# A change to a kernel

A Trainium2 kernel in raw Bass. Each change is traced through the code before it is run; then its result is given, and at the end why.

## The inputs

From the reference program:

~~~python
D_MODEL = 1024
BATCH = 1
SEQ = 1024
DEPTH = 1
D_MIX = D_MODEL
CONV_GROUPS = 4
CONV_WIDTH = D_MIX // 4
CONV_K = 3
SB_HEADS = 6
SB_HEAD_DIM = 64
SB_WIDTH = SB_HEADS * SB_HEAD_DIM
SB_BLOCK = 128
GLA_HEADS = 4
GLA_WIDTH = D_MIX - CONV_WIDTH - SB_WIDTH
GLA_DV = GLA_WIDTH // GLA_HEADS
GLA_DK = GLA_DV // 2
GLA_KEY_WIDTH = GLA_HEADS * GLA_DK
GLA_GATE_RANK = 16
GLA_GATE_NORM = 16.0
GLA_CHUNK = 64
PROJ_SIZES = (CONV_WIDTH, CONV_WIDTH, CONV_WIDTH,
              SB_WIDTH, SB_WIDTH, SB_WIDTH,
              GLA_KEY_WIDTH, GLA_KEY_WIDTH, GLA_WIDTH, GLA_WIDTH, GLA_GATE_RANK)
D_PROJ = 3 * CONV_WIDTH + 3 * SB_WIDTH + 2 * GLA_KEY_WIDTH + 2 * GLA_WIDTH + GLA_GATE_RANK
N_EXPERTS = 16
N_GROUPS = 4
EXPERTS_PER_GROUP = N_EXPERTS // N_GROUPS
TOP_K = 2
D_EXPERT = 512
ALPHA = (2 * DEPTH) ** 0.25
BETA = (8 * DEPTH) ** -0.25
LN_EPS = 1e-5
RMS_EPS = 1e-6
kernel_name = "hybrid_conv_sb_gla_grouped_moe_deepnorm"
_drawn_inputs = setup_inputs
def setup_inputs(seed: int = 0) -> dict:
    key = jax.random.key(seed)
    ks = jax.random.split(key, 20)
    f32 = jnp.float32
    nrm = lambda k, shape, s: jax.random.normal(k, shape, f32) * s
    x = nrm(ks[0], (BATCH, SEQ, D_MODEL), 1.0)
    w_in = nrm(ks[1], (DEPTH, D_MODEL, D_PROJ), D_MODEL ** -0.5)
    conv_w = nrm(ks[2], (DEPTH, CONV_K, CONV_WIDTH), CONV_K ** -0.5)
    conv_b = nrm(ks[3], (DEPTH, CONV_WIDTH), 0.01)
    gla_w_gate2 = nrm(ks[4], (DEPTH, GLA_GATE_RANK, GLA_KEY_WIDTH), GLA_GATE_RANK ** -0.5)
    gla_b_gate = nrm(ks[5], (DEPTH, GLA_KEY_WIDTH), 0.01)
    gla_norm_w = 1.0 + nrm(ks[6], (DEPTH, GLA_DV), 0.01)
    w_out = nrm(ks[7], (DEPTH, D_MIX, D_MODEL), D_MIX ** -0.5 * BETA)
    ln1_g = 1.0 + nrm(ks[8], (DEPTH, D_MODEL), 0.01)
    ln1_b = nrm(ks[9], (DEPTH, D_MODEL), 0.01)
    router_w = nrm(ks[10], (D_MODEL, N_EXPERTS), D_MODEL ** -0.5)
    router_bias = nrm(ks[11], (N_EXPERTS,), 0.01)
    w1 = nrm(ks[12], (DEPTH, N_EXPERTS, D_MODEL, D_EXPERT), D_MODEL ** -0.5)
    w3 = nrm(ks[13], (DEPTH, N_EXPERTS, D_MODEL, D_EXPERT), D_MODEL ** -0.5)
    w2 = nrm(ks[14], (DEPTH, N_EXPERTS, D_EXPERT, D_MODEL), D_EXPERT ** -0.5 * BETA)
    ln2_g = 1.0 + nrm(ks[15], (DEPTH, D_MODEL), 0.01)
    ln2_b = nrm(ks[16], (DEPTH, D_MODEL), 0.01)
    return {"x": x, "w_in": w_in, "conv_w": conv_w, "conv_b": conv_b,
            "gla_w_gate2": gla_w_gate2, "gla_b_gate": gla_b_gate, "gla_norm_w": gla_norm_w,
            "w_out": w_out, "ln1_g": ln1_g, "ln1_b": ln1_b,
            "router_w": router_w, "router_bias": router_bias,
            "w1": w1, "w3": w3, "w2": w2, "ln2_g": ln2_g, "ln2_b": ln2_b}
def setup_inputs(seed=0):
    import zlib
    import numpy as np
    out = dict(_drawn_inputs(seed))
    spreads = {}
    factors = {'conv_b': 6.544, 'gla_b_gate': 7.431, 'gla_norm_w': 5.377, 'ln2_g': 5.728, 'ln2_b': 5.715}
    for name, (base, spread) in spreads.items():
        noise = np.random.default_rng([zlib.crc32(name.encode()), seed]).standard_normal(out[name].shape)
        drawn = base * np.exp(spread * noise) if base else spread * noise
        out[name] = __import__('jax').numpy.asarray(drawn.astype(out[name].dtype))
    for name, factor in factors.items():
        out[name] = (out[name] * factor).astype(out[name].dtype)
    return out
~~~

## The kernel

This version passes the check below. Parts that the changes do not touch are left out, as marked.

~~~python
import math
import concourse.bass as bass
from concourse import mybir
from contextlib import ExitStack
F32, F32R, BF16 = mybir.dt.float32, mybir.dt.float32r, mybir.dt.bfloat16
I32, U32 = mybir.dt.int32, mybir.dt.uint32
ALU = mybir.AluOpType
ACT = mybir.ActivationFunctionType
AX = mybir.AxisListType
P = 128
D = 1024
T = 1024
NT = T // P
NK = D // P
# ... lines 15 to 21 left out
OFF = {}
# ... lines 23 to 75 left out
NE, NGRP = 16, 4
EPG = NE // NGRP
DE = 512
NF = DE // P
TW = 160
TR = TW - P
NQ = P // TR
DQ = D // NQ
NXR = 3
# ... lines 85 to 91 stand in the diff
    ctx = ExitStack()
    with ctx:
        base = 16512
        def at(name, offset, shape, dt=F32):
            return nc.alloc_sbuf_tensor_at(name, shape, dt, offset=base + offset)
        def sem(name):
            return ctx.enter_context(nc.semaphore(name))
        K = 1024
        xT_hi = at("xT_hi", 0, [P, NK, T], F32R)
        xT_lo = at("xT_lo", 32 * K, [P, NK, T], F32R)
        w_raw = at("w_raw", 64 * K, [P, 2, D])
# ... lines 103 to 114 left out
        R = 148 * K
# ... lines 116 to 132 left out
        ident = at("ident", C0, [P, P])
# ... lines 134 to 144 left out
        pp = [ctx.enter_context(nc.psum_tensor(f"bank{i}", [P, 512], F32)) for i in range(2)]
        pz = [ctx.enter_context(nc.psum_tensor(f"pz{i}", [P, 1024], F32)) for i in range(2)]
        pa_ = ctx.enter_context(nc.psum_tensor("bank6", [P, 512], F32))
        po = ctx.enter_context(nc.psum_tensor("bank7", [P, 512], F32))
# ... lines 149 to 168 left out
        def small(name, shape, dt=F32):
            place[0] += -place[0] % 32
            t = at(name, place[0], shape, dt)
            place[0] += math.prod(shape[1:]) * SMALL[dt]
            return t
# ... lines 174 to 177 left out
        tokg = small("tokg", [P, 2, NT, 2], U32)
        rows_u = small("rows_u", [P, 2, NT], U32)
# ... lines 180 to 185 left out
        zidl = at("zidl", C0 + 4224, [MAXPASS * NE, TW, 2], U32)
        trib = small("trib", [P, P], BF16)
        oneb = small("oneb", [P, P], BF16)
# ... lines 189 to 195 stand in the diff
        cmv = small("cmv", [P, NT, 2])
        crs = small("crs", [P, NT, 2])
# ... lines 198 to 202 left out
        firstA = small("firstA", [P, 2], U32)
        firstB = small("firstB", [P, 2], U32)
        M = 96 * K
        assert place[0] <= R + 53 * K
        rt = lambda n, o, s, dt=F32: at(n, M + o, s, dt)
# ... lines 208 to 226 left out
        oneh = rt("oneh", 24 * K, [P, 2, NT, TW], BF16)
        er = at("er", R, [P, NPIECE, D])
        eh = at("eh", 0, [P, NPIECE, D], F32R)
# ... lines 230 to 253 stand in the diff
                 "z_ps sig_ok scan_ok a_ok aT_ps aT_ev o_done o_ev conv_ok ggs_ok").split()
# ... lines 255 to 261 stand in the diff
        S = {n: sem(n) for n in names}
        block = ctx.enter_context(nc.Block())
# ... lines 264 to 270 left out
        def bank_of(f):
            return pp[0 if f >= FILL_F0 else f % 2][:, :]
# ... lines 273 to 277 left out
        w1v = I["w1"][0].rearrange("e (k p) f -> p e k f", p=P)
        w3v = I["w3"][0].rearrange("e (k p) f -> p e k f", p=P)
        w2v = I["w2"][0].rearrange("e (f p) d -> p e f d", p=P)
        def load_expert(sp, j, e, first=False):
            b = NE * j + e
# ... lines 283 to 294 stand in the diff
            eng.wait_ge(S["route_ok"], 3)
            n = eng.value_load(npi[0:1, 0:1], min_val=1, max_val=MAXPASS)
# ... lines 297 to 300 left out
        def experts_of(eng, j, block):
            block(NE * j, True)
# ... lines 303 to 313 stand in the diff
            dve.wait_ge(S[src], n)
            for h in range(2):
# ... lines 316 to 319 left out
            dve.tensor_scalar(rst[:, 0:1], bna[:, 1:2], LN_EPS, None, ALU.add).then_inc(S[done], 1)
        @block.sync
        def _(sp):
# ... lines 323 to 337 left out
            for n in range(2, 6):
                kind, hp = T_FIRST[n]
                src = OFF["g_q"] if kind == "gq" else OFF["g_k"]
# ... lines 341 to 347 left out
            for rows in (x1_dram, sum_dram):
                for r, n in ((T, P), (T + P, TR)):
                    sp.dma_start(rows[r:r + n, :].rearrange("r (c k) -> r c k", k=GLA_C),
                                 zeros[0:n, :].unsqueeze(1).to_broadcast([n, D // GLA_C, GLA_C])).then_inc(S["zrow_in"], 16)
# ... lines 352 to 360 left out
            def store_x1(i):
                for rows in (x1_dram, sum_dram):
                    sp.dma_start(rows[i * P:(i + 1) * P, :], x1[:, i % 2, :]).then_inc(S[f"x1_st{i % 2}"], 16)
            sp.wait_ge(S["wo_lo_ok"], NK)
# ... lines 365 to 400 left out
        def _(pool):
# ... lines 402 to 438 left out
            for g in range(NQ):
                pool.wait_ge(S["tokc_ok"], 12 + g)
                pool.memset(quad[g * TR:(g + 1) * TR, :], float(g)).then_inc(S["tokc_ok"], 1)
            pool.wait_ge(S["tokc_ok"], 12 + NQ)
# ... lines 443 to 453 left out
            for b in range(2):
                pool.wait_ge(S["first_ok"], 2 * b + 2)
                if b:
                    scatter(0)
                    pool.wait_ge(S["xtr_ps"], NXR * b)
                for buf, src, ids in ((xgA, x1_dram, firstA), (xgB, x1_quarters, firstB)):
                    pool.indirect_dma_start(buf[:, :], None, src, bass.IndirectOffsetOnAxis(ids[:, b:b + 1], 0)).then_inc(S["xg_in"], 16)
# ... lines 461 to 463 left out
            def load_index(b):
                pool.wait_ge(S["xg_in"], 32 * b)
                pool.sem_inc(S["pool_go"], 1)
                pool.dma_start(idxA[:, :], idl_dram[bass.ds(b * TW, P), :]).then_inc(S["idx_in"], 16)
                for g in range(NQ):
                    pool.dma_start(idxB[g * TR:(g + 1) * TR, :], idl_dram[bass.ds(b * TW + P, TR), :]).then_inc(S["idx_in"], 16)
            def gather(b):
                pool.wait_ge(S["idx_in"], 16 * (1 + NQ) * (b - 1))
                pool.sem_inc(S["pool_go"], 1)
                pool.tensor_scalar(idxQ[:, :], idxB[:, 0:1], float(NQ), quad[:, 0:1], ALU.mult, ALU.add).then_inc(S["idxq_ok"], 1)
                pool.wait_ge(S["idxq_ok"], b - 1)
                pool.wait_ge(S["xtr_ps"], NXR * b)
                pool.sem_inc(S["pool_go"], 1)
                pool.indirect_dma_start(xgA[:, :], None, x1_dram, bass.IndirectOffsetOnAxis(idxA[:, 0:1], 0)).then_inc(S["xg_in"], 16)
                pool.indirect_dma_start(xgB[:, :], None, x1_quarters, bass.IndirectOffsetOnAxis(idxQ[:, 0:1], 0)).then_inc(S["xg_in"], 16)
            def load_slots(b):
                if not first_block(b):
# ... lines 481 to 504 stand in the diff
                    for b in range(2):
                        load_index(NE * j + b)
# ... lines 507 to 525 left out
            for i in range(NT - 1):
                pool.wait_ge(S["cnorm_ok"], i + 1)
                pool.tensor_tensor(cx[:, i, :], cx[:, i, :], lnq[:, 1, :], ALU.add).then_inc(S["cfin_ok"], 1)
        def mm3(pe, dst, k_first, k_last, lhs, rhs, ks):
            for k in ks:
                lh, ll = lhs(k)
                rh, rl = rhs(k)
                pe.matmul(dst, lh, rh, start=(k == k_first), stop=False)
                pe.matmul(dst, lh, rl, start=False, stop=False)
                last = pe.matmul(dst, ll, rh, start=False, stop=(k == k_last))
            return last
# ... lines 537 to 539 left out
        def _(pe):
# ... lines 541 to 570 left out
            def x_transposes(i):
                pe.wait_ge(S[f"x_in{i}"], 16)
                for half in range(2):
                    c = 2 * i + half
                    if c >= 4:
                        pe.wait_ge(S["xt_lo"], c - 3)
                    for j in range(4):
                        k = 4 * half + j
                        last = pe.transpose(xt_bank[c % 4][:, j * P:(j + 1) * P], x_row[:, i, k * P:(k + 1) * P], ident[:, :])
                    last.then_inc(S["xt_ps"], 1)
# ... lines 581 to 759 left out
            pe.wait_ge(S["tokc_ok"], 13 + NQ)
# ... lines 761 to 769 left out
            for b in range(2):
                pe.wait_ge(S["oneh_ok"], b + 1)
                for i in range(NT):
                    pe.matmul(sids_bank[b][0], oneh[:, b, i, 0:P], idb[:, :, i], start=(i == 0), stop=(i == NT - 1), skip_group_check=True)
                for i in range(NT):
                    for g in range(NQ):
                        last = pe.matmul(sids_bank[b][1][g * TR:(g + 1) * TR, :], oneh[:, b, i, P:TW], idb[:, :, i],
                                         start=(i == 0), stop=(i == NT - 1), skip_group_check=True)
                last.then_inc(S["sids_ps"], 1)
# ... lines 779 to 834 stand in the diff
            if n < CHUNK_N0:
                return T_FILLS.index((n, 1)) + 1
# ... lines 837 to 845 left out
        def _(act):
# ... lines 847 to 860 left out
            def split_hi(n):
# ... lines 862 to 866 left out
                act.activation(hi[:, s, :], raw_chunk(n), ACT.Copy).then_inc(S["w_hi_ok"], 1)
            def evac(f, dst, scale=1.0, cols=512):
                act.wait_ge(S["proj_ps"], f + 1)
                act.activation(dst, bank_of(f)[:, 0:cols], ACT.Copy, scale=scale).then_inc(S["proj_ev"], 1)
            def x_hi_of(i):
                for half in range(2):
                    act.wait_ge(S["xt_ps"], 2 * i + half + 1)
                    act.activation(xT_hi[:, 4 * half:4 * half + 4, i * P:(i + 1) * P],
                                   xt_bank[(2 * i + half) % 4].rearrange("p (k t) -> p k t", k=4), ACT.Copy).then_inc(S["xt_hi"], 1)
# ... lines 876 to 881 left out
            for f, (n, half) in enumerate(T_FILLS):
# ... lines 883 to 889 left out
                dst = {"gq": gq[:, j, hsl], "gk": gk[:, j, hsl], "sq": qk0[:, 0, hsl], "sk": qk0[:, 1, hsl]}[kind]
# ... lines 891 to 962 left out
            def heads_out(n):
                p, i = PAIRS[n]
                act.wait_ge(S["o_done"], n + 1)
                act.activation(mix[:, 2 + p, i * P:(i + 1) * P], po[:, 0:P], ACT.Copy).then_inc(S["o_ev"], 1)
            def evac_fill(f):
                kind, j = FILL[f // 2]
                hsl = slice((f % 2) * 512, (f % 2) * 512 + 512)
                if kind in ("sq", "sk"):
                    dst = qk_of(j)[:, 0 if kind == "sq" else 1, hsl]
                    if j == 2:
                        act.wait_ge(S["z_ps"], NT)
                else:
                    dst = conv_in[:, {"cc": 0, "ch": 1, "cb": 2}[kind], hsl]
# ... lines 976 to 978 left out
            def split_wo_hi(k):
# ... lines 980 to 982 left out
                act.activation(wo_hi[:, k, :], wo_raw[k % 4], ACT.Copy).then_inc(S["wo_hi_ok"], 1)
# ... lines 984 to 1001 left out
            def mix_hi(i):
# ... lines 1003 to 1008 left out
                act.activation(mixh[:, i % 2, :, :], mix[:, :, i * P:(i + 1) * P], ACT.Copy).then_inc(S["mixh_ok"], 1)
            mix_hi(0)
            for k in range(2, NK):
# ... lines 1012 to 1016 left out
            act.dma_start(rw[:, :, :], I["router_w"].rearrange("(k p) e -> p k e", p=P)).then_inc(S["lnp_in"], 16)
            act.dma_start(rb[:, :], I["router_bias"].partition_broadcast(P)).then_inc(S["lnp_in"], 16)
# ... lines 1019 to 1025 stand in the diff
                    mix_hi(i + 1)
                if i == NT + 1:
                    act.wait_ge(S["ob_ps"], 2 * NT)
                    for p in range(4):
                        piece_hi(0, p)
                if i >= 2:
# ... lines 1032 to 1034 left out
                    act.activation(x1T[:, :, :], pz[1][:, :].rearrange("p (k t) -> p k t", k=NK), ACT.Copy).then_inc(S["x1t_ev"], 1)
                if i < NT:
                    act.wait_ge(S["bn_ok"], 4 * i + 4)
                    act.activation(rst[:, 0:1], rst[:, 0:1], ACT.Ln).then_inc(S["lrs_ok"], 1)
                    act.wait_ge(S["lrs_ok"], 2 * i + 1)
                    act.activation(rst[:, 1:2], rst[:, 0:1], ACT.Exp, scale=-0.5).then_inc(S["lrs_ok"], 1)
            for p in range(4, AHEAD):
# ... lines 1042 to 1104 stand in the diff
            act.wait_ge(S["lnq_in"], 32)
            act.activation(pz[0][:, :], lnq[:, 0, :], ACT.Copy).then_inc(S["lnq_ok"], 1)
            for i in range(NT):
# ... lines 1108 to 1110 left out
                act.activation(crs[:, i, 0:1], crs[:, i, 1:2], ACT.Exp, scale=-0.5).then_inc(S["clr_ok"], 1)
                act.wait_ge(S["clr_ok"], 2 * i + 2)
                act.wait_ge(S["cgain_ok"], i + 1)
                act.activation(cx[:, i, :], cx[:, i, :], ACT.Copy, scale=crs[:, i, 0:1]).then_inc(S["cnorm_ok"], 1)
        @block.vector
        def _(dve):
# ... lines 1117 to 1121 left out
            for i in range(NT):
# ... lines 1123 to 1127 left out
                for half in range(2):
                    c = 2 * i + half
                    dve.wait_ge(S["xt_hi"], c + 1)
                    dve.tensor_tensor(xT_lo[:, 4 * half:4 * half + 4, ts], xt_bank[c % 4].rearrange("p (k t) -> p k t", k=4),
                                      xT_hi[:, 4 * half:4 * half + 4, ts].bitcast(F32), ALU.subtract).then_inc(S["xt_lo"], 1)
# ... lines 1133 to 1135 left out
            for hp in range(2):
                if hp == 1:
                    dve.wait_ge(S["dec_ok"], 1)
                for half in range(2):
                    dve.wait_ge(S["gate_ps"], 2 * hp + half + 1)
                    dve.tensor_scalar(tA[:, half * 512:half * 512 + 512], gate_bank[2 * hp + half], bg[:, hp:hp + 1], -1.0,
                                      ALU.add, ALU.mult).then_inc(S["n_ok"], 1)
# ... lines 1143 to 1147 left out
                for c in range(T // GLA_C):
                    cs = slice(c * GLA_C, (c + 1) * GLA_C)
                    dve.tensor_tensor_scan(tA[:, cs], tB[:, cs], zeros[:, :], 0.0, ALU.add, ALU.add).then_inc(S["cs_ok"], 1)
                dve.wait_ge(S["gate_ps"], 4)
                dve.wait_ge(S["gexp_ok"], 3 * hp + 1)
                dve.tensor_tensor(gq[:, hp, :], gq[:, hp, :], tB[:, :], ALU.mult).then_inc(S["gmul_ok"], 1)
                dve.wait_ge(S["gexp_ok"], 3 * hp + 2)
                dve.tensor_tensor(kin[:, hp, :], gk[:, hp, :], tC[:, :], ALU.mult).then_inc(S["gmul_ok"], 1)
# ... lines 1156 to 1231 left out
            def weights_of(n, h):
# ... lines 1233 to 1238 left out
                dve.tensor_tensor(Bs[:, n % 2, h, 0:W - 1], Bs[:, n % 2, h, 0:W - 1], Qs[:, h, 1:W], ALU.mult).then_inc(S["a_ok"], 1)
            def split_wo_lo(k):
                dve.wait_ge(S["wo_hi_ok"], k + 1)
                dve.tensor_tensor(wo_lo[:, k, :], wo_raw[k % 4], wo_hi[:, k, :].bitcast(F32), ALU.subtract).then_inc(S["wo_lo_ok"], 1)
# ... lines 1243 to 1262 left out
            for i in range(NT):
# ... lines 1264 to 1270 left out
                for half in range(2):
                    hsl = slice(half * 512, half * 512 + 512)
                    dve.wait_ge(S["ob_ps"], 2 * i + half + 1)
                    dve.scalar_tensor_tensor(x1[:, s, hsl], xres[:, s, hsl], ALPHA, ob[s][half], ALU.mult, ALU.add).then_inc(S["res_ok"], 1)
                norm_stats(dve, x1, s, "res_ok", 2 * i + 2, "bn_ok", i, "lrs_ok")
                dve.wait_ge(S["lrs_ok"], 2 * i + 2)
                dve.tensor_scalar(x1[:, s, :], x1[:, s, :], bna[:, 0:1], rst[:, 1:2], ALU.subtract, ALU.mult).then_inc(S["x1_ok"], 1)
                if i == 0:
                    dve.wait_ge(S["lnp_in"], 16 * 4)
                for a, op in ((0, ALU.mult), (1, ALU.add)):
# ... lines 1281 to 1288 left out
                return t_[:, :, :].rearrange("p i (g j) -> p (i g) j", j=EPG)
            bc = lambda t_, n: t_.unsqueeze(1).to_broadcast([P, n, t_.shape[-1]])
# ... lines 1291 to 1300 stand in the diff
                piece_lo(0, p)
            dve.wait_ge(S["rexp_ok"], 1)
            dve.wait_ge(S["tokc_ok"], 13 + NQ)
            dve.wait_ge(S["mixl_ok"], NT)
            dve.tensor_copy(idb[:, :, :], idf[:, :, :]).then_inc(S["idb_ok"], 1)
            link(dve.tensor_scalar(rs[:, :, :], rs[:, :, :], 1.0, None, ALU.add))
            link(dve.reciprocal(rs[:, :, :], rs[:, :, :]))
            link(dve.tensor_tensor(rsel[:, :, :].rearrange("p (i g) j -> p i (g j)", g=NGRP), rs[:, :, :], bc(rb[:, :], NT), ALU.add))
            dve.tensor_tensor(rpair[:, :, 0:3], rsel[:, :, 0:3], rsel[:, :, 1:4], ALU.add).then_inc(S["route_step"], 1)
            dve.tensor_tensor(rpair[:, :, 3:5], rsel[:, :, 0:2], rsel[:, :, 2:4], ALU.add).then_inc(S["route_step"], 1)
# ... lines 1311 to 1333 left out
            for b in range(2):
                dve.scalar_tensor_tensor(skey[:, b, :], rpos[:, 0:NT, b], 1.0, rmask[:, :, b], ALU.add, ALU.mult).then_inc(S["skey_ok"], 1)
# ... lines 1336 to 1339 left out
            for b in range(2):
# ... lines 1341 to 1344 left out
                dve.scalar_tensor_tensor(firstA[:, b:b + 1], sids_bank[b][0][:, 1:2], float(P), sids[:, 2 * b:2 * b + 1],
                                         ALU.mult, ALU.add).then_inc(S["first_ok"], 1)
                dve.wait_ge(S["sids_ok"], 3 * b + 2)
                dve.scalar_tensor_tensor(sids[:, 4 + b:5 + b], sids_bank[b][1][:, 1:2], float(P), sids[:, 2 * b + 1:2 * b + 2],
                                         ALU.mult, ALU.add).then_inc(S["sids_ok"], 1)
                dve.wait_ge(S["sids_ok"], 3 * b + 3)
                dve.tensor_scalar(firstB[:, b:b + 1], sids[:, 4 + b:5 + b], float(NQ), quad[:, 0:1], ALU.mult, ALU.add).then_inc(S["first_ok"], 1)
# ... lines 1352 to 1354 left out
            dve.tensor_scalar(npi[:, :], rnp[:, :], 1.0, None, ALU.add).then_inc(S["route_ok"], 1)
# ... lines 1356 to 1362 left out
            link(dve.tensor_scalar(rr12[:, 0, :], rr12[:, 0, :], BIG, None, ALU.add))
            def row_gates(c):
                link(dve.tensor_tensor(rtmp[:, :, :], rrow[:, :, :], rr12[:, c, :].unsqueeze(2).to_broadcast([P, NT, NE]), ALU.is_equal))
                link(dve.scalar_tensor_tensor(rtmp[:, :, :], rtmp[:, :, :], 1.0 / ALPHA, rgate[:, :, :], ALU.mult, ALU.mult))
                link(dve.tensor_reduce(tokg[:, c, :, 1].bitcast(F32), rtmp[:, :, :], AX.X, ALU.add))
                dve.tensor_copy(rows_u[:, c, :], rr12[:, c, :]).then_inc(S["route_ok"], 1)
            row_gates(0)
            link(dve.scalar_tensor_tensor(rtmp[:, :, :], rrow[:, :, :], 1.0, rmask[:, :, :], ALU.add, ALU.mult))
            link(dve.tensor_reduce(rr12[:, 1, :], rtmp[:, :, :], AX.X, ALU.max))
# ... lines 1372 to 1426 stand in the diff
                if i < NT:
                    dve.wait_ge(S[f"cx_in{i}"], 16)
                    for h in range(2):
                        dve.bn_stats(cstat[:, i, h, :], cx[:, i, h * 512:h * 512 + 512]).then_inc(S["cbn_ok"], 1)
                if i >= 1:
# ... lines 1432 to 1434 left out
                    dve.scalar_tensor_tensor(cx[:, c, :], cx[:, c, :], cmv[:, c, 0:1], pz[0][:, :], ALU.subtract, ALU.mult)\
                        .then_inc(S["cgain_ok"], 1)
                if i < NT:
# ... lines 1438 to 1440 left out
                    dve.tensor_scalar(cmv[:, i, 1:2], cmv[:, i, 1:2], LN_EPS / ALPHA ** 2, None, ALU.add).then_inc(S["cbn_ok"], 1)
            dve.wait_ge(S["lnq_in"], 32)
            dve.wait_ge(S["cnorm_ok"], NT)
            dve.tensor_tensor(cx[:, NT - 1, :], cx[:, NT - 1, :], lnq[:, 1, :], ALU.add).then_inc(S["clast_ok"], 1)
# ... lines 1445 to 1460 left out
~~~

## The check

Each version is built for the chip and then run in the instruction-level simulator with its race detector on. The run must end, and the outputs must be finite and agree with the reference within bounds. A version can fail by a data race, a semaphore race, a deadlock, NaN or inf, wrong values, a read of memory that it has not written, or a refusal by the build. The simulator fills memory that was never written with NaN and refuses most reads of bytes that still belong to an earlier tile.

## Change 1, to the kernel above

~~~diff
--- before.py
+++ after.py
@@ -85,7 +85,7 @@
 MAXPASS = -(-T // TW)
 NROW = MAXPASS * NE * TW
 NPIECE = 3 * NF
-AHEAD = 6
+AHEAD = NF
 BIG = float(1 << 20)
 assert (FILL_N0 + 2 * NT) % 2 == 0
 def build(nc, I, out):
@@ -189,7 +189,8 @@
         idxA = small("idxA", [P, 2], U32)
         idxB = small("idxB", [P, 2], U32)
         slotA = small("slotA", [P, 2], U32)
-        slotB = small("slotB", [2 * TR, 2], U32)
+        slotB = small("slotB", [P, 2], U32)
+        slotQ = small("slotQ", [P, 1], U32)
         idxQ = small("idxQ", [P, 1], U32)
         quad = small("quad", [P, 1])
         cstat = small("cstat", [P, NT, 2, 6])
@@ -230,24 +231,33 @@
         el = at("el", 48 * K, [P, NPIECE, D], F32R)
         xgA = rt("xgA", 6 * K, [P, D])
         xgB = rt("xgB", 10 * K, [P, DQ])
-        xT2 = rt("xT2", 14 * K, [P, NK, 2, TW], F32R)
-        cross = rt("cross", 24 * K, [P, 2, 2, TW])
-        gu = rt("gu", 24 * K + 2560, [P, 2, 2, TW])
-        sil = rt("sil", 24 * K + 5120, [P, 2, TW])
-        hf = rt("hf", 24 * K + 6400, [P, NF, TW])
-        h2 = rt("h2", 24 * K + 8960, [P, NF, 2 * TW], F32R)
+        xB = rt("xB", 11 * K, [P, NK, TR])
+        xh = rt("xh", 12 * K, [P, NK, P], F32R)
+        xl = rt("xl", 16 * K, [P, NK, P], F32R)
+        silA = rt("silA", 20 * K, [P, DE])
+        hA = rt("hA", 22 * K, [P, DE])
+        hTh = rt("hTh", 30 * K, [P, NF, P], F32R)
+        hTl = rt("hTl", 32 * K, [P, NF, P], F32R)
+        silB = rt("silB", 34 * K, [P, P])
+        hB = rt("hB", 34 * K + 512, [P, P])
+        hTB = rt("hTB", 35 * K, [P, NF, TR])
+        yB = rt("yB", 36 * K, [P, DQ])
         yA = rt("yA", 38 * K, [P, D])
-        yB = rt("yB", 42 * K, [TR, D])
-        yBl = rt("yBl", 46 * K, [TR, D])
         cx = at("cx", R, [P, NT, D])
-        lnq = at("lnq", R + 32 * K, [P, 2, D])
+        lnq = rt("lnq", 42 * K, [P, 2, D])
         sids_bank = [[pp[0][:, 0:2], pp[1][:, 0:2]], [pz[0][:, 0:2], pz[0][:, 512:514]]]
         x1_dram = nc.dram_tensor("x1_scratch", [T + TW, D], F32).ap()
         x1_quarters = x1_dram.rearrange("t (g c) -> (t g) c", g=NQ)
         sum_dram = nc.dram_tensor("sum_scratch", [T + TW, D], F32).ap()
+        sum_quarters = sum_dram.rearrange("t (g c) -> (t g) c", g=NQ)
         idl_dram = nc.dram_tensor("slot_tokens", [NROW, 2], U32).ap()
         ob = [[pp[0][:, :], pp[1][:, :]], [pz[0][:, 0:512], pz[0][:, 512:1024]]]
-        xb = [pa_[:, :], po[:, :], pa_[:, 0:2 * P]]
+        xb = [pa_[:, :], po[:, :], pz[0][:, 512:512 + 2 * P]]
+        gA, uA = pz[0][:, 0:512], pz[0][:, 512:1024]
+        guB = pz[1][:, 0:2 * P]
+        hTA_bank = pz[0][:, 0:512].rearrange("p (f t) -> p f t", f=NF)
+        hTB_bank = pz[1][:, 2 * P:3 * P].rearrange("p (f s) -> p f s", f=NF)
+        yB_bank = pz[1][:, 512:512 + DQ]
         names = ("xt_ps xt_hi xt_lo w_in0 w_in1 wg_in w_hi_ok w_lo_ok proj_ps proj_ev gg_ev "
                  "const_in const_ok gate_ps n_ok m_ok ge_ok gl_ok gsp_ok cs_ok gexp_ok gmul_ok dec_ok sc_ps kt_ps kteN_ok sT_ok "
                  "kv_ps st_ok o_ps gsq_ok gms_ok rstd_ok gy_ok gyT_ps gyT_ev gs_ok "
@@ -255,7 +265,8 @@
         names += [f"x_in{i}" for i in range(NT)]
         names += ("wo_in0 wo_in1 wo_in2 wo_in3 wo_hi_ok wo_lo_ok xr_in0 xr_in1 lnp_in mixh_ok mixl_ok ob_ps res_ok bn_ok lrs_ok x1_ok x1_st0 x1_st1 "
                   "x1t_ps x1t_ev lg_ps rexp_ok route_step mask_ok pos_ps route_ok tokc_ok idb_ok skey_ok oneh_ok idxq_ok sids_ps sids_ok first_ok idl_z idl_st0 idl_st1 idx_in pool_go zrow_in xg_in slot_in y_gated "
-                  "piece_done eh_ok el_ok cross_ok sum_ok sil_ok h_ok hh_ok hl_ok xtr_ps xTh_ok xTl_ok rowsA_ps yA0_ev yA1_ev yBl_ok yB_ev y_out "
+                  "piece_done raw_done eh_ok el_ok guB_ps silB_ok hB_ok hTB_ps hTB_ok silA_ok hA_ok hTA_ps hTh_ok hTl_ok "
+                  "xtr_ps xTh_ok xTl_ok rowsA_ps yA0_ev yA1_ev yB_ev slotq_ok y_out "
                   "lnq_in lnq_ok cbn_ok clr_ok cgain_ok cnorm_ok clast_ok cfin_ok out_st").split()
         names += [f"e_in{p}" for p in range(NPIECE)]
         names += [f"{n}{i}" for n in ("cx_in",) for i in range(NT)]
@@ -283,12 +294,13 @@
             for p in range(NPIECE):
                 if not first:
                     sp.wait_ge(S["el_ok"], NPIECE * b - NPIECE + p + 1)
+                    sp.wait_ge(S["raw_done"], NPIECE * b - NPIECE + p + 1)
+                dst = er[:, p:p + 1, :]
                 if p < 2 * NF:
-                    src = (w1v, w3v)[p % 2][:, bass.ds(e, 1), :, (p // 2) * P:(p // 2 + 1) * P]
-                    dst = er[:, p:p + 1, :].rearrange("p e (k f) -> p e k f", k=NK)
+                    src = (w1v, w3v)[p // NF][:, bass.ds(e, 1), 2 * (p % NF):2 * (p % NF) + 2, :]
+                    dst = dst.rearrange("p e (k f) -> p e k f", k=2)
                 else:
                     src = w2v[:, bass.ds(e, 1), p - 2 * NF, :]
-                    dst = er[:, p:p + 1, :]
                 sp.dma_start(dst, src).then_inc(S[f"e_in{p}"], 16)
         def passes_of(eng, one_pass):
             one_pass(0)
@@ -303,11 +315,14 @@
             with eng.Fori(1, NE - 1) as e:
                 block(NE * j + e, True)
             block(NE * j + NE - 1, False)
+        ROUNDS = (0, 1, 2)
+        ROUNDS_FIRST = (2, 0, 1)
         def x_round(r):
             if r < 2:
-                return (xb[r].rearrange("p (d t) -> p d t", d=4), xT2[:, 4 * r:4 * r + 4, 0, 0:P], xT2[:, 4 * r:4 * r + 4, 1, 0:P])
-            rows = xT2[:, :, :, P:TW].rearrange("p (g c) a s -> p a c g s", g=NQ)
-            return xb[2].rearrange("p (c g s) -> p c g s", c=2, g=NQ), rows[:, 0], rows[:, 1]
+                return xb[r].rearrange("p (d t) -> p d t", d=4), xh[:, 4 * r:4 * r + 4, :], xl[:, 4 * r:4 * r + 4, :]
+            return xb[2].rearrange("p (c g s) -> p c g s", c=2, g=NQ), xB[:, :, :].rearrange("p (g c) s -> p c g s", g=NQ), None
+        def k_of(w, p, h=0):
+            return w[:, p, h * 512:(h + 1) * 512]
         def first_block(b):
             return isinstance(b, int) and b == 0
         def norm_stats(dve, buf, s, src, n, done, i, read):
@@ -481,24 +496,27 @@
                     pool.wait_ge(S["y_out"], 32 * b)
                     pool.sem_inc(S["pool_go"], 1)
                 pool.dma_start(slotA[:, :], idl_dram[bass.ds(b * TW, P), :]).then_inc(S["slot_in"], 16)
-                for g in range(2):
+                for g in range(NQ):
                     pool.dma_start(slotB[g * TR:(g + 1) * TR, :], idl_dram[bass.ds(b * TW + P, TR), :]).then_inc(S["slot_in"], 16)
             def add_rows(b):
-                pool.wait_ge(S["slot_in"], 48 * b + 48)
+                pool.wait_ge(S["slot_in"], 16 * (1 + NQ) * (b + 1))
+                pool.sem_inc(S["pool_go"], 1)
+                pool.tensor_scalar(slotQ[:, :], slotB[:, 0:1], float(NQ), quad[:, 0:1], ALU.mult, ALU.add).then_inc(S["slotq_ok"], 1)
+                pool.wait_ge(S["slotq_ok"], b + 1)
+                pool.wait_ge(S["yB_ev"], b + 1)
+                pool.sem_inc(S["pool_go"], 1)
+                if first_block(b):
+                    pool.tensor_scalar(yB[:, :], yB[:, :], slotB[:, 1:2].bitcast(F32), None, ALU.mult).then_inc(S["y_gated"], 1)
+                    pool.wait_ge(S["y_gated"], 1)
+                pool.indirect_dma_start(sum_quarters, bass.IndirectOffsetOnAxis(slotQ[:, 0:1], 0), yB[:, :], None, compute_op=ALU.add)\
+                    .then_inc(S["y_out"], 16)
                 pool.wait_ge(S["yA0_ev"], b + 1)
                 pool.wait_ge(S["yA1_ev"], b + 1)
                 pool.sem_inc(S["pool_go"], 1)
                 if first_block(b):
                     pool.tensor_scalar(yA[:, :], yA[:, :], slotA[:, 1:2].bitcast(F32), None, ALU.mult).then_inc(S["y_gated"], 1)
-                    pool.wait_ge(S["y_gated"], 1)
+                    pool.wait_ge(S["y_gated"], 2)
                 pool.indirect_dma_start(sum_dram, bass.IndirectOffsetOnAxis(slotA[:, 0:1], 0), yA[:, :], None, compute_op=ALU.add)\
-                    .then_inc(S["y_out"], 16)
-                pool.wait_ge(S["yB_ev"], 2 * b + 2)
-                pool.sem_inc(S["pool_go"], 1)
-                if first_block(b):
-                    pool.tensor_scalar(yB[:, :], yB[:, :], slotB[0:TR, 1:2].bitcast(F32), None, ALU.mult).then_inc(S["y_gated"], 1)
-                    pool.wait_ge(S["y_gated"], 2)
-                pool.indirect_dma_start(sum_dram, bass.IndirectOffsetOnAxis(slotB[0:TR, 0:1], 0), yB[:, :], None, compute_op=ALU.add)\
                     .then_inc(S["y_out"], 16)
             def pool_pass(j):
                 if not isinstance(j, int):
@@ -779,56 +797,75 @@
             def x_transposes(b, rounds):
                 pe.wait_ge(S["xg_in"], 32 * b + 32)
                 for r in rounds:
-                    if r == 2:
-                        pe.wait_ge(S["xTl_ok"], NXR * b + 1)
                     for d in range(4 if r < 2 else 2):
                         rows = xgA[:, (4 * r + d) * P:(4 * r + d + 1) * P] if r < 2 else xgB[:, d * P:(d + 1) * P]
                         last = pe.transpose(xb[r][:, d * P:(d + 1) * P], rows, ident[:, :])
                     last.then_inc(S["xtr_ps"], 1)
+            def spare_gu(b):
+                for p in range(2 * NF):
+                    pe.wait_ge(S[f"e_in{p}"], 16 * b + 16)
+                    m = p // NF
+                    for h in range(2):
+                        k = 2 * (p % NF) + h
+                        for g in range(NQ):
+                            last = pe.matmul(guB[g * TR:(g + 1) * TR, m * P:(m + 1) * P], xB[:, k, :],
+                                             er[:, p, h * 512 + g * P:h * 512 + (g + 1) * P],
+                                             start=(k == 0), stop=(k == NK - 1), skip_group_check=True)
+                    last.then_inc(S["raw_done"], 1)
+            def rows_gu(b, m):
+                for p in range(NF * m, NF * m + NF):
+                    pe.wait_ge(S["el_ok"], NPIECE * b + p + 1)
+                    for h in range(2):
+                        k = 2 * (p - NF * m) + h
+                        last = mm3(pe, (gA, uA)[m], 0, NK - 1, lambda k: (xh[:, k, :], xl[:, k, :]),
+                                   lambda k: (k_of(eh, p, h), k_of(el, p, h)), [k])
+                    last.then_inc(S["piece_done"], 1)
             def pe_block(b, nxt):
-                pe.wait_ge(S["xTl_ok"], NXR * b + NXR)
-                for f in range(NF):
-                    if f >= 2 or not first_block(b):
-                        pe.wait_ge(S["sum_ok"], 4 * b + f - 1)
-                    if f == 1 and not first_block(b):
-                        pe.wait_ge(S["yB_ev"], 2 * b)
-                    for w in range(2):
-                        p = 2 * f + w
-                        bank = pz[f % 2][:, w * 512:w * 512 + 2 * TW]
-                        pe.wait_ge(S["el_ok"], NPIECE * b + p + 1)
-                        for k in range(NK):
-                            ks = slice(k * P, (k + 1) * P)
-                            pe.matmul(bank, eh[:, p, ks], xT2[:, k, :, :].rearrange("p a t -> p (a t)"),
-                                      start=(k == 0), stop=False, skip_group_check=True)
-                            last = pe.matmul(bank[:, 0:TW], el[:, p, ks], xT2[:, k, 0, :], start=False, stop=(k == NK - 1),
-                                             skip_group_check=True)
-                        last.then_inc(S["piece_done"], 1)
+                pe.wait_ge(S["xTh_ok"], NXR * b + (1 if first_block(b) else NXR))
+                spare_gu(b)
+                pe.wait_ge(S["xTl_ok"], 2 * b + 2)
+                rows_gu(b, 0)
+                rows_gu(b, 1)
+                pe.wait_ge(S["hB_ok"], b + 1)
+                pe.transpose(pz[1][:, 2 * P:3 * P], hB[:, :], ident[:, :]).then_inc(S["hTB_ps"], 1)
                 if nxt:
                     x_transposes(b + 1, (0, 1))
+                pe.wait_ge(S["hA_ok"], b + 1)
+                for f in range(NF):
+                    last = pe.transpose(gA[:, f * P:(f + 1) * P], hA[:, f * P:(f + 1) * P], ident[:, :])
+                last.then_inc(S["hTA_ps"], 1)
+                if nxt:
+                    x_transposes(b + 1, (2,))
+                pe.wait_ge(S["hTB_ok"], b + 1)
+                if not first_block(b):
+                    pe.wait_ge(S["yB_ev"], b)
+                for f in range(NF):
+                    p = 2 * NF + f
+                    pe.wait_ge(S[f"e_in{p}"], 16 * b + 16)
+                    for g in range(NQ):
+                        last = pe.matmul(yB_bank[g * TR:(g + 1) * TR, :], hTB[:, f, :], er[:, p, g * DQ:(g + 1) * DQ],
+                                         start=(f == 0), stop=(f == NF - 1), skip_group_check=True)
+                    last.then_inc(S["raw_done"], 1)
+                pe.wait_ge(S["hTl_ok"], b + 1)
                 if not first_block(b):
                     pe.wait_ge(S["yA0_ev"], b)
                     pe.wait_ge(S["yA1_ev"], b)
                 for f in range(NF):
-                    pe.wait_ge(S["hl_ok"], 4 * b + f + 1)
-                    pe.wait_ge(S["el_ok"], NPIECE * b + 2 * NF + f + 1)
+                    p = 2 * NF + f
+                    pe.wait_ge(S["el_ok"], NPIECE * b + p + 1)
                     for half in range(2):
-                        w = slice(half * 512, half * 512 + 512)
-                        last = mm3(pe, pp[half][:, :], 0, NF - 1, lambda f: (h2[:, f, 0:P], h2[:, f, TW + TR:]),
-                                   lambda f: (eh[:, 2 * NF + f, w], el[:, 2 * NF + f, w]), [f])
+                        last = mm3(pe, pp[half][:, :], 0, NF - 1, lambda f: (hTh[:, f, :], hTl[:, f, :]),
+                                   lambda f: (k_of(eh, p, half), k_of(el, p, half)), [f])
                         if f == NF - 1:
                             last.then_inc(S["rowsA_ps"], 1)
-                if nxt:
-                    x_transposes(b + 1, (2,))
-                for f in range(NF):
-                    for half in range(2):
-                        w = slice(half * 512, half * 512 + 512)
-                        pe.matmul(pz[1][0:2 * TR, w], h2[:, f, P:TW + TR], eh[:, 2 * NF + f, w],
-                                  start=(f == 0), stop=False, skip_group_check=True)
-                        last = pe.matmul(pz[1][0:TR, w], h2[:, f, P:TW], el[:, 2 * NF + f, w], start=False, stop=(f == NF - 1),
-                                         skip_group_check=True)
-                    last.then_inc(S["piece_done"], 1)
+                        elif half:
+                            last.then_inc(S["piece_done"], 1)
             def pe_pass(j):
-                x_transposes(NE * j, range(NXR))
+                if isinstance(j, int):
+                    pe.wait_ge(S["first_ok"], 4)
+                else:
+                    pe.wait_ge(S["hA_ok"], NE * j)
+                x_transposes(NE * j, ROUNDS_FIRST)
                 experts_of(pe, j, pe_block)
             passes_of(pe, pe_pass)
         def last_fill(n):
@@ -1019,7 +1056,10 @@
             def piece_hi(b, p):
                 act.wait_ge(S[f"e_in{p}"], 16 * b + 16)
                 if not (isinstance(b, int) and b == 0):
-                    act.wait_ge(S["piece_done"], NPIECE * b - NPIECE + p + 1)
+                    if p < NPIECE - 1:
+                        act.wait_ge(S["piece_done"], (NPIECE - 1) * (b - 1) + p + 1)
+                    else:
+                        act.wait_ge(S["rowsA_ps"], 2 * b)
                 act.activation(eh[:, p, :], er[:, p, :], ACT.Copy).then_inc(S["eh_ok"], 1)
             for i in range(NT + 2):
                 if i + 1 < NT:
@@ -1042,63 +1082,51 @@
                 piece_hi(0, p)
             act.wait_ge(S["lg_ps"], NT)
             act.activation(rs[:, :, :], pa_[:, 0:NT * NE].rearrange("p (i e) -> p i e", e=NE), ACT.Exp, scale=-1.0).then_inc(S["rexp_ok"], 1)
-            def x_hi(b, rounds=range(NXR)):
+            def x_hi(b, rounds, order=ROUNDS):
                 for r in rounds:
                     src, hi, _ = x_round(r)
-                    act.wait_ge(S["xtr_ps"], NXR * b + r + 1)
+                    act.wait_ge(S["xtr_ps"], NXR * b + order.index(r) + 1)
                     act.activation(hi, src, ACT.Copy).then_inc(S["xTh_ok"], 1)
             def act_block(b, nxt):
-                for f in range(NF):
-                    act.wait_ge(S["piece_done"], NPIECE * b + 2 * f + 2)
-                    act.activation(cross[:, f % 2, :, :], pz[f % 2][:, :].rearrange("p (w c) -> p w c", w=2)[:, :, TW:2 * TW],
-                                   ACT.Copy).then_inc(S["cross_ok"], 1)
-                    if nxt and f < NF - 1:
-                        piece_hi(b + 1, 2 * f)
-                    act.wait_ge(S["sum_ok"], 4 * b + f + 1)
-                    act.activation(sil[:, f % 2, :], gu[:, f % 2, 0, :], ACT.Silu).then_inc(S["sil_ok"], 1)
-                    if nxt and f < NF - 1:
-                        piece_hi(b + 1, 2 * f + 1)
-                    act.wait_ge(S["h_ok"], 4 * b + f + 1)
-                    act.activation(h2[:, f, 0:TW], hf[:, f, :], ACT.Copy).then_inc(S["hh_ok"], 1)
+                piece_hi(b, 4)
+                piece_hi(b, 5)
+                act.wait_ge(S["raw_done"], NPIECE * b + 2 * NF)
+                act.activation(silB[:, :], guB[:, 0:P], ACT.Silu).then_inc(S["silB_ok"], 1)
+                for p in range(6, 10):
+                    piece_hi(b, p)
+                act.wait_ge(S["piece_done"], (NPIECE - 1) * b + NF)
+                act.activation(silA[:, :], gA, ACT.Silu).then_inc(S["silA_ok"], 1)
+                piece_hi(b, 10)
+                piece_hi(b, 11)
+                act.wait_ge(S["hTB_ps"], b + 1)
+                act.activation(hTB[:, :, :], hTB_bank, ACT.Copy).then_inc(S["hTB_ok"], 1)
                 if nxt:
-                    x_hi(b + 1, (0, 1))
-                    piece_hi(b + 1, 2 * NF - 2)
-                    piece_hi(b + 1, 2 * NF - 1)
-                    x_hi(b + 1, (2,))
-                act.wait_ge(S["rowsA_ps"], 2 * b + 2)
+                    x_hi(b + 1, (0,))
+                act.wait_ge(S["hTA_ps"], b + 1)
+                act.activation(hTh[:, :, :], hTA_bank, ACT.Copy).then_inc(S["hTh_ok"], 1)
+                if nxt:
+                    x_hi(b + 1, (1, 2))
+                    piece_hi(b + 1, 0)
+                act.wait_ge(S["raw_done"], NPIECE * b + NPIECE)
                 if not first_block(b):
                     act.wait_ge(S["y_out"], 32 * b)
-                if first_block(b):
-                    act.activation(yA[:, 512:], pp[1][:, :], ACT.Copy).then_inc(S["yA1_ev"], 1)
-                else:
-                    act.wait_ge(S["slot_in"], 48 * b + 48)
-                    act.activation(yA[:, 512:], pp[1][:, :], ACT.Copy, scale=slotA[:, 1:2].bitcast(F32)).then_inc(S["yA1_ev"], 1)
+                    act.wait_ge(S["slot_in"], 16 * (1 + NQ) * (b + 1))
+                act.activation(yB[:, :], yB_bank, ACT.Copy, scale=1.0 if first_block(b) else slotB[:, 1:2].bitcast(F32))\
+                    .then_inc(S["yB_ev"], 1)
                 if nxt:
-                    for p in range(2 * NF, NPIECE - 1):
+                    for p in range(1, 4):
                         piece_hi(b + 1, p)
-                act.wait_ge(S["piece_done"], NPIECE * b + NPIECE)
-                if not first_block(b):
-                    act.wait_ge(S["yB_ev"], 2 * b)
-                for half in range(2):
-                    act.activation(yBl[:, half * 512:half * 512 + 512], pz[1][TR:2 * TR, half * 512:half * 512 + 512], ACT.Copy,
-                                   scale=1.0 if first_block(b) else slotB[TR:2 * TR, 1:2].bitcast(F32))\
-                        .then_inc(S["yBl_ok"], 1)
-                if nxt:
-                    piece_hi(b + 1, NPIECE - 1)
+                act.wait_ge(S["rowsA_ps"], 2 * b + 2)
+                act.activation(yA[:, 512:], pp[1][:, :], ACT.Copy, scale=1.0 if first_block(b) else slotA[:, 1:2].bitcast(F32))\
+                    .then_inc(S["yA1_ev"], 1)
             def act_pass(j):
                 b0 = NE * j
                 if isinstance(j, int):
                     act.wait_ge(S["res_ok"], 2 * NT)
-                    piece_hi(b0, AHEAD)
-                    piece_hi(b0, AHEAD + 1)
-                    x_hi(b0)
-                    for p in range(AHEAD + 2, NPIECE):
+                else:
+                    for p in range(4):
                         piece_hi(b0, p)
-                else:
-                    for p in range(NPIECE):
-                        piece_hi(b0, p)
-                        if p == 5:
-                            x_hi(b0)
+                x_hi(b0, ROUNDS_FIRST, ROUNDS_FIRST)
                 experts_of(act, j, act_block)
             passes_of(act, act_pass)
             act.preload_act_table_set("natural_log_exp_and_others")
@@ -1291,10 +1319,10 @@
             def piece_lo(b, p):
                 dve.wait_ge(S["eh_ok"], NPIECE * b + p + 1)
                 dve.tensor_tensor(el[:, p, :], er[:, p, :], eh[:, p, :].bitcast(F32), ALU.subtract).then_inc(S["el_ok"], 1)
-            def x_lo(b, rounds=range(NXR)):
-                for r in rounds:
+            def x_lo(b, order=ROUNDS):
+                for r in (0, 1):
                     src, hi, lo = x_round(r)
-                    dve.wait_ge(S["xTh_ok"], NXR * b + r + 1)
+                    dve.wait_ge(S["xTh_ok"], NXR * b + order.index(r) + 1)
                     dve.tensor_tensor(lo, src, hi.bitcast(F32), ALU.subtract).then_inc(S["xTl_ok"], 1)
             dve.wait_ge(S["ob_ps"], 2 * NT)
             for p in range(AHEAD):
@@ -1372,55 +1400,38 @@
             link(dve.tensor_scalar(rr12[:, 1, :], rr12[:, 1, :], -1.0, None, ALU.add))
             row_gates(1)
             def dve_block(b, nxt):
-                for f in range(NF):
-                    dve.wait_ge(S["cross_ok"], 4 * b + f + 1)
-                    if f >= 2 or not first_block(b):
-                        dve.wait_ge(S["h_ok"], 4 * b + f - 1)
-                    dve.tensor_tensor(gu[:, f % 2, :, :], pz[f % 2][:, :].rearrange("p (w c) -> p w c", w=2)[:, :, 0:TW],
-                                      cross[:, f % 2, :, :], ALU.add).then_inc(S["sum_ok"], 1)
-                    if nxt and f < NF - 1:
-                        piece_lo(b + 1, 2 * f)
-                    dve.wait_ge(S["sil_ok"], 4 * b + f + 1)
-                    dve.tensor_tensor(hf[:, f, :], sil[:, f % 2, :], gu[:, f % 2, 1, :], ALU.mult).then_inc(S["h_ok"], 1)
-                    if nxt and f < NF - 1:
-                        piece_lo(b + 1, 2 * f + 1)
-                    dve.wait_ge(S["hh_ok"], 4 * b + f + 1)
-                    dve.tensor_tensor(h2[:, f, TW + TR:], hf[:, f, 0:P], h2[:, f, 0:P].bitcast(F32), ALU.subtract)
-                    dve.tensor_tensor(h2[:, f, TW:TW + TR], hf[:, f, P:], h2[:, f, P:TW].bitcast(F32), ALU.subtract).then_inc(S["hl_ok"], 1)
+                piece_lo(b, 4)
+                piece_lo(b, 5)
+                dve.wait_ge(S["silB_ok"], b + 1)
+                if not first_block(b):
+                    dve.wait_ge(S["hTB_ps"], b)
+                dve.tensor_tensor(hB[:, :], silB[:, :], guB[:, P:2 * P], ALU.mult).then_inc(S["hB_ok"], 1)
+                for p in range(6, NPIECE):
+                    piece_lo(b, p)
+                dve.wait_ge(S["piece_done"], (NPIECE - 1) * b + 2 * NF)
+                dve.wait_ge(S["silA_ok"], b + 1)
+                if not first_block(b):
+                    dve.wait_ge(S["hTA_ps"], b)
+                dve.tensor_tensor(hA[:, :], silA[:, :], uA, ALU.mult).then_inc(S["hA_ok"], 1)
+                dve.wait_ge(S["hTh_ok"], b + 1)
+                dve.tensor_tensor(hTl[:, :, :], hTA_bank, hTh[:, :, :].bitcast(F32), ALU.subtract).then_inc(S["hTl_ok"], 1)
                 if nxt:
-                    x_lo(b + 1, (0, 1))
-                    piece_lo(b + 1, 2 * NF - 2)
-                    piece_lo(b + 1, 2 * NF - 1)
-                    x_lo(b + 1, (2,))
+                    x_lo(b + 1)
+                    for p in range(4):
+                        piece_lo(b + 1, p)
                 dve.wait_ge(S["rowsA_ps"], 2 * b + 1)
-                if not first_block(b):
-                    dve.wait_ge(S["y_out"], 32 * b)
                 if first_block(b):
                     dve.tensor_copy(yA[:, 0:512], pp[0][:, :]).then_inc(S["yA0_ev"], 1)
                 else:
-                    dve.wait_ge(S["slot_in"], 48 * b + 48)
+                    dve.wait_ge(S["y_out"], 32 * b)
+                    dve.wait_ge(S["slot_in"], 16 * (1 + NQ) * (b + 1))
                     dve.tensor_scalar(yA[:, 0:512], pp[0][:, :], slotA[:, 1:2].bitcast(F32), None, ALU.mult).then_inc(S["yA0_ev"], 1)
-                if nxt:
-                    for p in range(2 * NF, NPIECE - 1):
-                        piece_lo(b + 1, p)
-                for half in range(2):
-                    dve.wait_ge(S["yBl_ok"], 2 * b + half + 1)
-                    dve.scalar_tensor_tensor(yB[:, half * 512:half * 512 + 512], pz[1][0:TR, half * 512:half * 512 + 512],
-                                             1.0 if first_block(b) else slotB[0:TR, 1:2].bitcast(F32), yBl[:, half * 512:half * 512 + 512],
-                                             ALU.mult, ALU.add).then_inc(S["yB_ev"], 1)
-                if nxt:
-                    piece_lo(b + 1, NPIECE - 1)
             def dve_pass(j):
                 b0 = NE * j
-                if isinstance(j, int):
-                    x_lo(b0)
-                    for p in range(AHEAD, NPIECE):
+                if not isinstance(j, int):
+                    for p in range(4):
                         piece_lo(b0, p)
-                else:
-                    for p in range(NPIECE):
-                        piece_lo(b0, p)
-                        if p == 5:
-                            x_lo(b0)
+                x_lo(b0, ROUNDS_FIRST)
                 experts_of(dve, j, dve_block)
             passes_of(dve, dve_pass)
             for i in range(NT + 1):
~~~

### Trace

1. The diff in order.
 - `AHEAD` goes from 6 to 4.
 - `slotB` becomes [128, 2] and `slotQ` is added.
 - The expert buffers from M+11K to M+38K are replaced by `xB xh xl silA hA hTh hTl silB hB hTB yB`. `lnq` moves from R+32K to M+42K. `sum_quarters` is added, and `xb[2]` moves from `bank6` to `pz[0]` bank 1.
 - Semaphores: `raw_done`, `hTA_ps`, `slotq_ok` and others appear; `sum_ok`, `cross_ok`, `yBl_ok` and others go.
 - `load_expert` slices w1 and w3 by k pairs and also waits `raw_done`.
 - Pool scatters yB by quarters before yA.
 - The PE, ACT and DVE block bodies are rewritten, and ACT and DVE interleave the splits differently.

2. Space. xB is 8·32·4 = 1024 B (11K–12K). xh and xl take 4 KiB each (12K–20K). silA and hA take 2 KiB each (20K–24K). hTh and hTl take 30K–34K. silB and hB are 512 B each from 34K, hTB is 512 B at 35K, yB is 1 KiB at 36K, yA is 38K–42K and lnq is 42K–50K. M+50K is 146K, below R = 148K. No two overlap, and `oneh` (5 KiB) ends at 29K. The small area grows by one 32-byte slot; its total cannot be formed.

3. Weight layout. Piece p < 8 takes k = 2(p%4) and the next k, all 512 columns, of w1 for p//4 = 0 and w3 for 1. `k_of(eh, p, h)` and `er[:, p, h * 512 + g * P...]` read the same layout. xgB partition g·32+s holds quarter g, whose 128-column pieces are k = 2g+c; `"p (g c) s -> p c g s"` agrees. hB is [(g s), 128], so its transpose gives columns (f s) with f = g, which is `hTB_bank`. yB rows (g s) scatter to token·4+g through slotQ. The values are consistent.

4. Accumulation bits: does the w3 group in guB damage w1? Group m = 0 ends at p = 3 before m = 1 starts at p = 4. By the Trainium skill's PSUM page, a first matmul clears bits over the bank and its quadrants but not data, and nothing adds to m = 0 afterwards. The four g outputs lie in separate quadrants. The yB groups are one per quadrant in bank 1.

5. Piece counters. `piece_done` gains 8 in rows_gu and 3 in the last loop (f = 0..2, half 1), so 11; `rowsA_ps` gains 2. `piece_hi(b, 10)` for b = 1 waits 11, and piece 11 waits `rowsA_ps` 2. silA waits 11b+4 and hA waits 11b+8, both exact. `raw_done` gains 8+4 = 12 in order of p, which fits SP's 12(b−1)+p+1. The eh and el orders stay 0 to 11, with 0–3 of b+1 split in block b.

6. Can the new interleave lock?
 - PE spare_gu(b) needs loads 0–7; SP needs el and raw of b−1, done in block b−1.
 - ACT splits 4 and 5, waits raw 12b+8, then does silB; DVE does hB, then splits 6–11. PE rows_gu(b,1) needs el 8, which follows.
 - hA follows piece_done 11b+8. ACT's wait for `hTB_ps` follows PE's `hB_ok`; its x_hi(b+1, 0) follows the transposes after it.
 - Round 2 follows hA, so ACT reaches `raw_done` 12b+12 after hTB_ok, which it gave earlier.
 - Later slot waits need y_out 32b from Pool's add_rows(b−1), which needs only block b−1.
 Every edge points backwards, apart from Pool's left-out call order.

7. First trip of x. ROUNDS_FIRST issues 2, 0, 1. ACT waits xtr_ps 1, 2, 3; PE's wait `xTh_ok` 1 is xB. DVE waits xTh_ok 2 for r = 0 and 3 for r = 1. In block 1 the order is 0, 1, 2 and PE waits 3·1+3 = 6, covering xB. A dynamic pass start waits `hA_ok` NE·j before touching `pz[0]` bank 1, and then 3b+3. Counts agree.

8. Bank `pz[0]`. Round 2 of b+1 writes bank 1 after `hA_ok` b+1, whose DVE instruction read uA. rows_gu(b+1, 1) overwrites it after xTh_ok 3(b+1)+3. Bank 0: silA reads gA, hA waits silA, the transposes wait hA, and PE waits hTl_ok, itself after hTh_ok, before the next block. In block 0 the DVE reads of `sids_bank[1]` end by `first_ok` 4, and `pe.wait_ge(S["first_ok"], 4)` stands in pe_pass.

9. Bank `pz[1]`. guB is read by ACT then DVE; the hB transpose waits hB_ok; the next spare_gu comes after PE's `hTB_ok`. yB_bank is bank 1, guarded by `yB_ev` b. PE matmuls complete in issue order by the skill's TensorE page, so x_hi's xtr_ps also covers earlier PE reads of xB and xh.

10. SBUF reuse. silB(b+1) follows raw 12(b+1)+8, behind PE's hB_ok b+1. hB waits `hTB_ps` b and hA waits `hTA_ps` b. silA(b+1) follows piece_done behind hA_ok. hTh and hTB rewrites follow transposes that PE issues after the last matmuls reading them. xl's rewrite follows xTh of the next block, behind rows_gu.

11. Outputs. Does the yB scatter, now first, disturb `y_out` waits? For b = 1 Pool has waited y_out 32 in load_slots before loading slots, so y_out is already at least 32 when yB's DMA is issued. A DVE wait for 32 still pending can therefore only be met by block 0's two DMAs. ACT's yA1 has no own y_out wait, but ACT passed 32b at yB. slotQ is rewritten only after slot_in 80(b+1), behind y_out 32b, so the indices are free. The first block gates yB (y_gated 1) and then yA (2), both waited. Within a block the two scatters name different slots; their token uniqueness comes from left-out routing.

12. The new early start: pe_block(0) used to wait xTl_ok, which DVE gave after row_gates; spare_gu now starts after xTh_ok 1. Do routing temporaries still live in guB's bank, in M+11K–14K or in silB's 512 bytes? Part of xh beyond 14K was already written without that fence. The lines that place rpos, rrow and rtmp are left out, so this stays an open risk; nothing printed puts one of them there.

13. Tail. cx covers er pieces 0–7, which PE now reads raw; sum rows are final only after y_out, whose yB part follows raw_done 12. The cx load line is left out. ACT's write of `pz[0]` follows rowsA_ps of the last block, hence hTl_ok. lnq no longer overlaps er.

14. Operands. xB, er and hTB are fp32 pairs, fp32r pairs go to mm3, Pool touches no PSUM, and DVE's two-input ops take at most one PSUM tensor. These are legal.

15. Weighing: every printed edge closes. The riskiest new access is spare_gu(0)'s write to `pz[1]` during routing, covered as far as printed lines show by `first_ok` 4 and xTh_ok. The forecast is a pass, with a race in that unseen overlap as the main alternative.

Verdict before the run: it passes the check (chance of passing: 71 in 100).

### Result

The version passed the check. It also gave the right result on a Trainium2 chip.

## Why change 1 passed

A near version read memory that it had not written, or went out of bounds:

~~~text
RuntimeError: Attempt to read data for sbuf tensor er_150 (id: 107) accessed memory that's potentially conflicting with
  - lnq_168 (line 96, 
~~~

From that version to this one:

~~~diff
--- before.py
+++ after.py
@@ -245,5 +245,5 @@
         yA = rt("yA", 38 * K, [P, D])
         cx = at("cx", R, [P, NT, D])
-        lnq = at("lnq", R + 32 * K, [P, 2, D])
+        lnq = rt("lnq", 42 * K, [P, 2, D])
         sids_bank = [[pp[0][:, 0:2], pp[1][:, 0:2]], [pz[0][:, 0:2], pz[0][:, 512:514]]]
         x1_dram = nc.dram_tensor("x1_scratch", [T + TW, D], F32).ap()
~~~

The version holds because `lnq` no longer shares bytes with `er`. `er = at("er", R, [P, NPIECE, D])` takes twelve 4 KiB pieces, R to R+48K. The old `lnq` at R+32K, 8 KiB long, lay on pieces 8 and 9, the first two w2 pieces.

In the passing kernel before the change, the printed readers of raw `er` are the splits, `piece_hi` and `piece_lo`; the matmuls read `eh` and `el`. Those bytes were therefore dead once their splits ended. The change adds a later reader: the spare rows' matmuls take `er[:, p, g * DQ:(g + 1) * DQ]` with `p = 2 * NF + f`, counted by `raw_done`.

The near version differs in the `lnq` line alone. Its message names a read of `er_150` conflicting with `lnq_168`; likely one of these raw reads of piece 8 or 9, though the text is cut before the pair, and the lines that load `lnq` are left out.

`lnq = rt("lnq", 42 * K, [P, 2, D])` puts it at M+42K to M+50K, above `yA` (ends M+42K) and below R, which is M+52K. The old `yB` and `yBl` stood there, and the diff removes them. The deciding rule comes from the check and the message: a read of bytes that belong at that time to another tensor is in most cases refused. A shared address alone is not, since `cx` still lies on pieces 0 to 7 of `er`. The chip run was also right.

The trace in hindsight. Step 2's placement of `lnq` and step 13's "lnq no longer overlaps er" decided it, but step 13 gives the overlap one clause and does not say why it had become harmful: PE now reads w2 pieces 8 and 9 raw. Step 1 is false in "from M+11K to M+38K": the replaced buffers begin at M+14K with `xT2`, and `yB` and `yBl` at M+42K to M+50K go too, which is what frees the new place. Step 15 ranks `spare_gu(0)` riskiest instead. Steps 6, 11, 12 and 13 rest partly on left-out lines; the result settles for this run step 12's doubt about routing temporaries and `pz[1]`, Pool's call order and the `cx` load.

To carry over. When a change makes an engine read a staging buffer directly where only copies of it were read before, list each tensor placed over those bytes and check that it is moved or waits for the new reader.
